# A change to a kernel

A Trainium2 kernel in raw Bass. Each change is traced through the code before it is run; then its result is given, and at the end why.

## The inputs

From the reference program:

~~~python
D_MODEL = 1024
BATCH = 1
SEQ = 256
DEPTH = 2
GRID_W = 64
CTX_LEN = 256
N_HEADS_A = 4
DH_A = 64
DV_A = 2 * DH_A
WIDTH_A = N_HEADS_A * DV_A
N_HEADS_B = 4
DK_B = 64
DV_B = 64
WIDTH_BK = N_HEADS_B * DK_B
WIDTH_B = N_HEADS_B * DV_B
FN_GROUPS = 4
FN_GROUP_DIM = 64
WIDTH_C = FN_GROUPS * FN_GROUP_DIM
MIX_WIDTH = WIDTH_A + WIDTH_B + WIDTH_C
PROJ_SIZES = (WIDTH_A, WIDTH_A, WIDTH_A, WIDTH_BK, WIDTH_BK, WIDTH_BK, WIDTH_B, WIDTH_B, WIDTH_C)
PROJ_WIDTH = 3 * WIDTH_A + 3 * WIDTH_BK + 2 * WIDTH_B + WIDTH_C
D_FF = 2816
CONV_W = 3
Q_BLOCK = 128
CHUNK = 64
ROPE_BASE = 10000.0
EPS = 1e-6
N_MIXERS = 2
CONV_EXPAND = 2
CONV_WIDTH = D_MODEL * CONV_EXPAND
CONV_K = 3
HEAD_DIM = 64
HEADS_PER_GROUP = D_MODEL // HEAD_DIM
DILATED_GROUPS = ((128, 1), (512, 4), (2048, 16))
N_GROUPS = len(DILATED_GROUPS)
ATTN_WIDTH = HEADS_PER_GROUP * HEAD_DIM
QKV_COLS = N_GROUPS * 3 * ATTN_WIDTH
BLOCK = 128
N_BUCKETS = 32
MAX_DISTANCE = 2048
N_CONV_LAYERS = (DEPTH + 1) // 2
def setup_inputs(seed=0):
    out = dict(first_inputs(seed))
    for name, value in second_inputs(seed + 1).items():
        if name != "x":
            out[name + "_2"] = value
    return out
def setup_inputs(seed=0):
    import zlib
    import numpy as np
    out = dict(_drawn_inputs(seed))
    spreads = {}
    factors = {'lam_qk': 4.407,
     'subln_w': 3.04,
     'hgrn_norm_w': 6.316,
     'conv_b': 4.745,
     'attn_norm_2': 2.802,
     'attn_q_gain_2': 6.793,
     'attn_k_gain_2': 6.529}
    for name, (base, spread) in spreads.items():
        noise = np.random.default_rng([zlib.crc32(name.encode()), seed]).standard_normal(out[name].shape)
        drawn = base * np.exp(spread * noise) if base else spread * noise
        out[name] = __import__('jax').numpy.asarray(drawn.astype(out[name].dtype))
    for name, factor in factors.items():
        out[name] = (out[name] * factor).astype(out[name].dtype)
    return out
~~~

## The kernel

This version passes the check below. Parts that the changes do not touch are left out, as marked.

~~~python
import math
from contextlib import ExitStack
import numpy as np
import concourse.bass as bass
from concourse import mybir
F32 = mybir.dt.float32
F32R = mybir.dt.float32r
U8 = mybir.dt.uint8
ALU = mybir.AluOpType
ACT = mybir.ActivationFunctionType
AX = mybir.AxisListType
P = 128
DM = 1024
KT = DM // P
SEQ = 256
NT = 4
# ... lines 17 to 19 left out
DFF = 2816
FT = DFF // P
CEXP = 2048
ET = CEXP // P
NG = 3
# ... lines 25 to 34 stand in the diff
def scan_matrices():
# ... lines 36 to 103 left out
class Signal:
    def __init__(self, sem, keys):
        self.sem = sem
        self.count = {k: i + 1 for i, k in enumerate(keys)}
    def after(self, key):
        return self.count[key]
# ... lines 110 to 115 left out
def program(nc, A, wide_c, mask_c, hot_c, tab_c, out):
# ... lines 117 to 121 left out
    with ctx:
# ... lines 123 to 129 left out
        ht_r = at_top("mixer_scratch", KT * 512, F32, SLOTS * SLOT)
        ht_b = at_top("mixer_scratch_2", KT * 512, F32, SLOTS * SLOT + KT * 512)
        ring_hi = sb("weights_high", HIGH * SLOT, F32R)
        res = sb("residual", NT * DM)
        arena = sb("arena", 12288)
        mg = sb("merge_and_gates", 6144)
# ... lines 136 to 163 left out
        HF = arena[:, 0:FT * 512].rearrange("p (f n) -> p f n", f=FT)
# ... lines 165 to 207 left out
        SE = ht_r[:, 2048:2568].rearrange("p (b n) -> p b n", b=2)
        KD = ht_r[:, 2568:3080].rearrange("p (b n) -> p b n", b=2)
        rope_t = scr[:, 1536:2048].rearrange("p (b n) -> p b n", b=2)
# ... lines 211 to 219 stand in the diff
        n_t = scr[:, 1024:2048].rearrange("p (b n) -> p b n", b=2)
# ... lines 221 to 232 left out
        slot_in = [sem(f"slot_in{i}") for i in range(SLOTS)]
        slot_part = sem("slot_read_part_way")
        read_at, parts_read = [], [0]
        full = sem("psum_full")
# ... lines 237 to 249 left out
        def S(name, keys):
            return Signal(sem(name), keys)
# ... lines 252 to 268 left out
        def units(li):
            out_ = []
# ... lines 271 to 276 stand in the diff
        z_ready = S("z_ready", [u for u in UN if is_full(*u)])
# ... lines 278 to 282 left out
        def att_units(li):
            return [(t, h) for t in (range(NT) if li == 0 else range(2, NT)) for h in range(NH_A)]
# ... lines 285 to 290 left out
        FK = [(li, f) for li in range(DEPTH) for f in range(FT)]
        f_mid = S("ff_centre", [(li, 2 * f2 + j, a) for li in range(DEPTH) for f2 in range(FT // 2) for a in range(2) for j in range(2)])
        f_exp = S("ff_silu", FK)
        f_out = S("ff_product", FK)
# ... lines 295 to 301 left out
        BU = [(h, t) for h in range(NH) for t in range(2)]
# ... lines 303 to 307 left out
        def column(rows_ap, n, halves=False):
            c0 = ncol[0]
            ncol[0] += n
            done = 0
# ... lines 312 to 320 left out
        for li in range(DEPTH):
# ... lines 322 to 343 left out
        def pcol(key, j=0):
# ... lines 345 to 354 left out
        FILL = {"start": [(0, n) for n in range(8)],
                ("w_in", 0): [(0, n) for n in range(8, 20)],
                ("w_up", 0): [(0, n) for n in range(20, 24)] + [(1, n) for n in range(8)],
                ("w_in", 1): [(1, n) for n in range(8, 20)],
# ... lines 359 to 364 stand in the diff
            return FILL[stage][n - 1:n] if n else []
        def plan_ada(li, n):
            by_columns(("ada", li, n), A["w_ada"][li, :, :], 256 * n)
        W_IN = [("qa", 0, 0), ("qa", 1, 256), ("ka", 0, 512), ("ka", 1, 768), ("va", 0, 1024), ("va", 1, 1024),
                ("ihgh", 0, 2304), ("ihgh", 1, 2304), ("qh", 0, 1536), ("uf", 0, 2816), ("zz", 0, 1792), ("zz", 1, 1792)]
        DOWN = [(4 * i, min(4, FT - 4 * i)) for i in range((FT + 3) // 4)]
        for n in range(8):
            plan_ada(0, n)
        for li in range(DEPTH):
# ... lines 374 to 392 left out
        C_IN = (1, 2, 3, 0)
# ... lines 394 to 418 left out
        for li in range(DEPTH):
# ... lines 420 to 430 left out
        def bank(key, n=512):
# ... lines 432 to 436 left out
        def taken_after(key):
            return taken_of(key), group[key] // BANKS + 1
# ... lines 439 to 444 stand in the diff
# ... lines 445 to 447 left out
        def _(pe):
# ... lines 449 to 480 left out
            def norm(N):
                first = True
                for k in range(KT):
                    o = open_group((N, k))
                    for t in norm_tiles(N):
                        if first:
                            pe.wait_ge(scaled.sem, scaled.after((N, t)))
# ... lines 488 to 490 left out
            def wait_normed(N):
                pe.wait_ge(ht_done.sem, ht_done.after((N, KT - 1)))
            def ada(li, n):
                wh, wl = halves(weights(("ada", li, n)), KT)
                o = open_group(("ada", li, n))
                for k in range(KT):
                    pe.matmul(o[0:4, 0:256], cond[:, k, :], wh[:, k, :], start=(k == 0), stop=False)
                    last = pe.matmul(o[0:4, 0:256], cond[:, k, :], wl[:, k, :], start=False, stop=(k == KT - 1))
                last.then_inc(full, 1)
                release()
            def ada_spread(li, n):
                pe.wait_ge(*taken_after(("ada", li, n)))
# ... lines 503 to 535 left out
            def w_in(li):
                live = range(NT) if li == 0 else range(2, NT)
                xcols = slice(0, 512) if li == 0 else slice(256, 512)
                wait_normed(("n1", li))
                n = 0
                def after():
                    for lj in fill(("w_in", li), n):
                        ada(*lj)
                    for lj in spread(("w_in", li), n):
                        ada_spread(*lj)
# ... lines 546 to 583 left out
            def fourier(li):
                streams = (0, 1) if li == 0 else (1,)
                pe.wait_ge(s_wf, 16 * (li + 1))
                for s in streams:
# ... lines 588 to 601 left out
                    pe.wait_ge(*taken_after(("f2", li, s)))
# ... lines 603 to 608 left out
            def hgrn(li):
# ... lines 610 to 632 left out
                def apply(i):
                    d, t = un[i]
                    b = i % 2
                    if is_full(li, i):
# ... lines 637 to 641 left out
                        for lp in range(4):
                            for par in range(2):
                                o = open_group(("S", li, i, lp, par))
                                r = slice(64 * par, 64 * par + 64)
                                for lv in range(2):
                                    level = 2 * lp + lv
                                    for p in range(2):
# ... lines 649 to 651 left out
                                        else:
# ... lines 653 to 660 stand in the diff
                                pe.wait_ge(*taken_after(("SU", li, i - 2)))
                            for p in range(2):
                                h = 2 * p + par
                                last = pe.matmul(o[:, p * 64:(p + 1) * 64], ACC[:, d, par, p, :], IH[:, t, h * 64:(h + 1) * 64],
# ... lines 665 to 679 left out
# ... lines 680 to 686 stand in the diff
# ... lines 687 to 689 left out
            def attention(li):
                au = att_units(li)
# ... lines 692 to 694 left out
                for t in range(NT):
                    pe.wait_ge(*taken_after(("va", li, t)))
                U = len(au)
                for st in range(U + 3):
# ... lines 699 to 713 left out
                    if 0 <= st - 2 < U:
# ... lines 715 to 719 left out
                        for j in range(nj):
                            last = pe.matmul(o[:, 0:P], AT[:, u % 2, j * P:(j + 1) * P], VA[:, j, h * P:(h + 1) * P],
                                             start=(j == 0), stop=(j == nj - 1))
                        last.then_inc(full, 1)
                    if 0 <= st - 3 < U:
                        u = st - 3
# ... lines 726 to 731 stand in the diff
                    pe.wait_ge(*taken_after(("oT", li, u)))
                for p in range(2):
                    pe.wait_ge(*taken_after(("rec", li, p)))
# ... lines 735 to 767 left out
            def ffn(li):
                xcols = slice(0, 512) if li == 0 else slice(256, 512)
                live = range(NT) if li == 0 else range(2, NT)
                norm(("n2", li))
                wait_normed(("n2", li))
# ... lines 773 to 790 left out
            for n in range(9):
                for lj in fill("start", n):
                    ada(*lj)
                for lj in spread("start", n):
                    ada_spread(*lj)
            for li in range(DEPTH):
# ... lines 797 to 804 stand in the diff
            wait_normed(("cn", 0))
            for e in range(ET // 2):
                for q in C_IN:
# ... lines 808 to 821 left out
            wait_normed(("an", 0))
# ... lines 823 to 855 left out
            U = len(BU)
# ... lines 857 to 900 left out
        def _(sp):
            sp.dma_start(wide[:, :], wide_c).then_inc(s_const, 16)
            sp.dma_start(arena[:, 0:2 * LEVELS * P], mask_c).then_inc(s_const, 16)
# ... lines 904 to 907 left out
            for n, (key, src) in enumerate(plan):
                if n >= SLOTS:
                    sp.wait_ge(*read_at[n - SLOTS])
                _, k, m = src.shape
                sp.dma_start(slot(n)[:, 0:k * m].rearrange("p (k n) -> p k n", k=k), src).then_inc(slot_in[n % SLOTS], 16)
# ... lines 913 to 919 left out
        def _(pool):
# ... lines 921 to 925 left out
            def pow_norm(N):
                for t in norm_tiles(N):
# ... lines 928 to 941 stand in the diff
# ... lines 942 to 946 left out
# ... lines 947 to 954 stand in the diff
                pool.wait_ge(res_new.sem, res_new.after(("w_down", li)))
# ... lines 956 to 977 left out
        def _(act):
# ... lines 979 to 984 left out
            def split_next():
                n = next_slot[0]
                if n == len(plan):
                    return
                next_slot[0] += 1
                used = plan[n][1].shape[1] * plan[n][1].shape[2]
                act.wait_ge(slot_in[n % SLOTS], 16 * (n // SLOTS + 1))
                if n >= HIGH:
                    act.wait_ge(*read_at[n - HIGH])
                act.activation(hi_slot(n)[:, 0:used], slot(n)[:, 0:used], ACT.Copy).then_inc(hi_in.sem, 1)
            def norm(N):
                for t in norm_tiles(N):
# ... lines 997 to 1002 left out
                    elif t == norm_tiles(N)[0]:
                        act.wait_ge(res_new.sem, res_new.after({("n2", 0): ("w_out", 0), ("n1", 1): ("w_down", 0), ("n2", 1): ("w_out", 1),
# ... lines 1005 to 1011 left out
                for k in range(KT):
                    act.wait_ge(full, full_after((N, k)))
                    if k >= 2:
                        act.wait_ge(ht_done.sem, ht_done.after((N, k - 2)))
                    x, v = bank((N, k)), n_t[:, k % 2, :]
                    if N[0] in ("n1", "n2"):
                        m = 0 if N[0] == "n1" else 2
                        if 0 in norm_tiles(N):
                            act.activation(v[:, 0:256], x[:, 0:256], ACT.Identity, scale=nscale[:, k, 1:2],
                                           bias=modt[:, N[1], m, k, 1:2]).then_inc(scalar_step, line.one())
                        act.activation(v[:, 256:512], x[:, 256:512], ACT.Identity, scale=nscale[:, k, 0:1],
# ... lines 1023 to 1028 stand in the diff
                act.activation(grow[:, ADA_NO[li, n] % 2, :], bank(key)[0:4, 0:256], ACT.Copy).then_inc(taken_of(key), 1)
            def w_in(li):
                lo = 0 if li == 0 else 256
# ... lines 1032 to 1038 left out
                for n, (name, h, _) in enumerate(W_IN):
# ... lines 1040 to 1053 left out
                    elif name == "qh":
                        for p in range(2):
                            evict(("qh", li, p), QH[:, p, lo:512], 512 - lo)
# ... lines 1057 to 1066 stand in the diff
                act.wait_ge(scalar_step, line.n)
# ... lines 1068 to 1081 left out
                        act.activation(BG[:, t, :], BG[:, t, :], ACT.Ln, bias=1.0).then_inc(b_soft.sem, 1)
# ... lines 1083 to 1088 stand in the diff
                    for f in range(2):
                        evict(("f1", li, s, f), FS[:, f, :], 512)
                    evict(("f2", li, s), YT4, 512)
# ... lines 1092 to 1095 left out
            def hgrn(li):
                def gates(i):
                    b = i % 2
                    if is_full(li, i):
                        for p in range(2):
                            for hf in range(2):
                                key = ("E", li, i, p, hf)
                                act.wait_ge(full, full_after(key))
                                if i >= 2 and is_full(li, i - 2):
                                    act.wait_ge(full, full_after(("O", li, i - 2, 1)))
                                act.activation(XE[b][:, p, 4 * hf:4 * hf + 4, :],
                                                         bank(key).rearrange("p (l n) -> p l n", l=4), ACT.Exp).then_inc(taken_of(key), 1)
                    if i < 6:
                        key = ("suf", li, i)
                        act.wait_ge(full, full_after(key))
                        if i >= 2:
                            act.wait_ge(*taken_after(("SU", li, i - 2)))
                        act.activation(SE[:, b, 0:258], bank(key, 258), ACT.Exp).then_inc(taken_of(key), 1)
                gates(0)
# ... lines 1115 to 1125 stand in the diff
                lam_init = 0.8 - 0.6 * math.exp(-0.3 * li)
                for st in range(U + 3):
                    if st < U:
                        u = st
                        t, h = au[u]
# ... lines 1131 to 1147 left out
                    if 0 <= st - 2 < U:
# ... lines 1149 to 1155 left out
                        act.activation(ON[:, u % 2, :], bank(("av", li, u), P), ACT.Square,
                                       scale=1.0 / math.sqrt(128.0), accum_out=ossq[:, b]).then_inc(o_sq.sem, 1)
                    if 0 <= st - 3 < U:
                        u = st - 3
                        t, h = au[u]
# ... lines 1161 to 1166 stand in the diff
                    act.wait_ge(full, full_after(last_read))
                elif n >= 2:
                    act.wait_ge(*read_at[item[FS_KEYS[FS_KEYS.index(key) - 2]]])
                act.activation(HH[:, b:b + nrow, lo:lo + X.shape[2]], X[:, r0:r0 + nrow, :], ACT.Copy).then_inc(part_hi.sem, 1)
            def ffn(li):
# ... lines 1172 to 1177 stand in the diff
                            f = 2 * f2 + j
                            if f2:
                                act.wait_ge(f_out.sem, f_out.after((li, f - 2)))
                            key = ("u", li, f, a)
# ... lines 1182 to 1199 stand in the diff
                evict(("cols", c), cols[:, c * P:c * P + n], n)
            act.wait_ge(*taken_after(("cols", 0)))
# ... lines 1202 to 1209 stand in the diff
            for li in range(DEPTH):
# ... lines 1211 to 1223 stand in the diff
            norm(("cn", 0))
            for e2 in range(ET // 2):
                for q in C_IN:
                    for j in range(2):
                        e = 2 * e2 + j
# ... lines 1229 to 1231 left out
                        if q == 1:
                            if e >= 2:
                                act.wait_ge(c_out.sem, c_out.after(e - 2))
# ... lines 1235 to 1245 stand in the diff
                for key in four:
# ... lines 1247 to 1255 left out
            for g, a, j in A_IN:
# ... lines 1257 to 1275 left out
                    pend = []
# ... lines 1277 to 1283 stand in the diff
                    h, t = BU[u]
# ... lines 1285 to 1304 left out
        def _(dve):
            line = Line()
            next_slot = [0]
            def split_next():
                n = next_slot[0]
                if n == len(plan):
                    return
                next_slot[0] += 1
                used = plan[n][1].shape[1] * plan[n][1].shape[2]
                dve.wait_ge(hi_in.sem, hi_in.after(split_keys[n]))
                dve.tensor_tensor(slot(n, ring_lo)[:, 0:used], slot(n)[:, 0:used], hi_slot(n)[:, 0:used], ALU.subtract).then_inc(lo_in.sem, 1)
            def norm(N):
                m = {"n1": 0, "n2": 2}.get(N[0])
                if m is not None:
                    dve.tensor_scalar(nscale, modt[:, N[1], m + 1, :, :], 1.0, None, ALU.add).then_inc(vector_step, line.one())
# ... lines 1320 to 1323 left out
                for t in norm_tiles(N):
                    dve.wait_ge(row_scale.sem, row_scale.after((N, t)))
                    if N == ("fn", 0):
                        if t == 2:
                            dve.wait_ge(s_fw, 16)
                        done = vector_step if t == 2 else res_new.sem
                        dve.scalar_tensor_tensor(RES[:, t, :], RES[:, t, :], rstd[:, t:t + 1], GB[:, 0, :],
                                                 ALU.mult, ALU.mult).then_inc(done, line.one() if t == 2 else 1)
# ... lines 1332 to 1335 left out
                lo = 0 if 0 in norm_tiles(N) else 256
                for k in range(KT):
                    v = n_t[:, k % 2, lo:512]
                    dve.wait_ge(*taken_after((N, k)))
# ... lines 1340 to 1345 stand in the diff
                if sec in GATES:
                    if q == 0:
                        seen_gb[0] += 32 if li == 0 else 16
                        dve.wait_ge(s_gb, seen_gb[0])
                    for s in range(2 if li == 0 else 1):
                        k2 = ("gb", li, n, s)
                        dve.wait_ge(full, full_after(k2))
                        d = GB[:, s, q * 256:(q + 1) * 256]
                        dve.tensor_tensor(d, bank(k2, 256), d, ALU.add).then_inc(taken_of(k2), 1)
                else:
                    m = {0: 0, 1: 1, 3: 2, 4: 3}[sec]
                    key = ("mc", li, n)
                    dve.wait_ge(full, full_after(key))
                    c0 = col["b_ada", li] + 2 * n
                    bb = cols[:, c0:c0 + 2].unsqueeze(2).to_broadcast([P, 2, 2])
                    dve.tensor_tensor(modt[:, li, m, 2 * q:2 * q + 2, :], bank(key, 4).rearrange("p (k s) -> p k s", s=2), bb,
                                      ALU.add).then_inc(taken_of(key), 1)
                    dve.wait_ge(*taken_after(key))
            def w_in(li):
                if li:
# ... lines 1366 to 1370 left out
                    dve.wait_ge(vector_step, line.n)
# ... lines 1372 to 1378 stand in the diff
                                dve.wait_ge(full, full_after(key))
                                b = hd % 2
                                dve.tensor_tensor(rope_t[:, b, :], bank(key, 256), sinT, ALU.mult).then_inc(vector_step, line.one())
# ... lines 1382 to 1392 stand in the diff
                for t in range(NT):
# ... lines 1394 to 1396 left out
                    done = vector_step if li else g_ready.sem
                    dve.scalar_tensor_tensor(GL[:, t, :], z, 0.0, SP[:, t, :], ALU.min,
                                             ALU.subtract).then_inc(done, line.one() if li else 1)
# ... lines 1400 to 1409 left out
                if li:
                    dve.wait_ge(vector_step, line.n)
# ... lines 1412 to 1417 stand in the diff
                    d, t = un[i]
                    b = i % 2
                    if is_full(li, i):
# ... lines 1421 to 1445 left out
                def apply(i):
                    d, t = un[i]
                    b = i % 2
                    if is_full(li, i):
                        for lp in range(4):
                            dve.wait_ge(full, full_after(("S", li, i, lp, 1)))
                            for lv in range(2):
# ... lines 1453 to 1461 left out
# ... lines 1462 to 1467 stand in the diff
                            o = OREC[:, t, :].rearrange("p (q a n) -> p q a n", q=2, a=2)[:, :, par, :]
# ... lines 1469 to 1496 left out
# ... lines 1497 to 1503 stand in the diff
                for t in live:
# ... lines 1505 to 1508 left out
# ... lines 1509 to 1514 stand in the diff
# ... lines 1515 to 1517 left out
# ... lines 1518 to 1523 stand in the diff
                lam_init = 0.8 - 0.6 * math.exp(-0.3 * li)
                for st in range(U + 3):
                    if st < U:
                        u = st
                        t, h = au[u]
                        n = 256 if t < 2 else 512
                        b = u % 2
                        for c in range(2):
                            dve.wait_ge(full, full_after(("s", li, u, c)))
# ... lines 1533 to 1538 stand in the diff
                        dve.reciprocal(arec[:, b, :], asum[:, b, :]).then_inc(vector_step, line.one())
                        dve.wait_ge(vector_step, line.n)
                        dve.tensor_tensor(arec[:, b, 1:2], arec[:, b, 1:2], neglam[:, li:li + 1], ALU.mult).then_inc(vector_step, line.one())
                        dve.tensor_scalar(E2[:, b, 0, 0:n], E2[:, b, 0, 0:n], arec[:, b, 0:1], None, ALU.mult).then_inc(vector_step, line.one())
                        dve.wait_ge(vector_step, line.n)
                        dve.scalar_tensor_tensor(E2[:, b, 0, 0:n], E2[:, b, 1, 0:n], arec[:, b, 1:2],
                                                                       E2[:, b, 0, 0:n], ALU.mult, ALU.add).then_inc(a_ready.sem, 1)
                    if 0 <= st - 2 < U:
                        u = st - 2
                        b = u % 2
# ... lines 1549 to 1554 stand in the diff
                    dve.wait_ge(full, full_after(key))
                    r = RES[:, t, c * 512:(c + 1) * 512]
                    if not gated:
                        dve.tensor_tensor(r, bank(key), r, ALU.add).then_inc(taken_of(key), 1)
                        continue
# ... lines 1560 to 1568 left out
            def split_rows(X, key, n, r0, nrow, lo):
                b = 4 * (n % 2)
                dve.wait_ge(part_hi.sem, part_hi.after(key))
                c = slice(lo, lo + X.shape[2])
                dve.tensor_tensor(HL[:, b:b + nrow, c], X[:, r0:r0 + nrow, :], HH[:, b:b + nrow, c], ALU.subtract).then_inc(part_lo.sem, 1)
            def ffn(li):
                norm(("n2", li))
                lo = 0 if li == 0 else 256
                live = range(NT) if li == 0 else range(2, NT)
                w = 512 - lo
                ns = w // 256
                def conv(f, a):
# ... lines 1581 to 1584 left out
                    dve.scalar_tensor_tensor(o3[:, :, 1:256], u3[:, :, 0:255], pcol(("cw", li, 0), a * FT + f),
                                             o3[:, :, 1:256], ALU.mult, ALU.add).then_inc(vector_step, line.one())
                    dve.wait_ge(vector_step, line.n)
# ... lines 1588 to 1609 stand in the diff
                add_out(("w_down", li), live, 1, True, res_new)
            dve.wait_ge(s_const, 32)
            dve.tensor_copy(masks[:, :], arena[:, 0:2 * LEVELS * P]).then_inc(s_mask, 1)
            dve.memset(EPS_COL, EPS).then_inc(s_eps, 1)
            dve.wait_ge(s_small, 16 * len(small_ins))
            for li in range(DEPTH):
                for a in range(2):
                    dve.tensor_tensor_reduce(out=lam_tmp, in0=lam_rows[:, li, 2 * a, :], in1=lam_rows[:, li, 2 * a + 1, :],
# ... lines 1618 to 1625 stand in the diff
# ... lines 1626 to 1634 left out
            for n in range(9):
                for lj in fill("start", n):
                    split_next()
                for lj in spread("start", n):
                    ada(*lj)
# ... lines 1640 to 1647 stand in the diff
                    split_rows(MT[:, :, lo:512], ("w_out", li, 0, r0), n, r0, 4, lo)
# ... lines 1649 to 1656 stand in the diff
            norm(("cn", 0))
            for e2 in range(ET // 2):
                for q in C_IN:
                    for j in range(2):
# ... lines 1661 to 1673 left out
                        if q == 0:
                            dve.wait_ge(*taken_after(("c", e, 3)))
                            dve.wait_ge(full, full_after(key))
# ... lines 1677 to 1686 stand in the diff
            dve.wait_ge(full, full_after("vec"))
            dve.tensor_copy(vec, bank("vec")[0:NG * NH, 0:384]).then_inc(taken_of("vec"), 1)
            norm(("an", 0))
# ... lines 1690 to 1699 left out
            for g, a, j in A_IN:
# ... lines 1701 to 1710 left out
# ... lines 1711 to 1717 stand in the diff
# ... lines 1718 to 1789 left out
~~~

## The check

Each version is built for the chip and then run in the instruction-level simulator with its race detector on. The run must end, and the outputs must be finite and agree with the reference within bounds. A version can fail by a data race, a semaphore race, a deadlock, NaN or inf, wrong values, a read of memory that it has not written, or a refusal by the build. The simulator fills memory that was never written with NaN and refuses most reads of bytes that still belong to an earlier tile.

## Change 1, to the kernel above

~~~diff
--- before.py
+++ after.py
@@ -25,10 +25,10 @@
 NH = 16
 LEVELS = 8
 BANKS = 8
-SLOTS = 4
+SLOTS = 3
 SLOT = KT * 256
 SMALL = 364
-HIGH = 2
+HIGH = 3
 NEG = -1.0e30
 def level_block(level):
     return 2 ** (level - 1)
@@ -211,9 +211,9 @@
         FS = ht_r[:, 0:1024].rearrange("p (f n) -> p f n", f=2)
         YT4 = ht_r[:, 1024:1536].rearrange("p (f n) -> p f n", f=2)
         wf = scr[:, 3072:3584].rearrange("p (f n) -> p f n", f=2)
-        E2 = ht_r[:, 0:2048].rearrange("p (b c n) -> p b c n", b=2, c=2)
-        AT = ht_r[:, 2048:3072].rearrange("p (b n) -> p b n", b=2)
-        ON = ht_r[:, 3072:3328].rearrange("p (b n) -> p b n", b=2)
+        E2 = ht_b[:, 2048:4096].rearrange("p (b c n) -> p b c n", b=2, c=2)
+        AT = arena[:, 6144:7168].rearrange("p (b n) -> p b n", b=2)
+        ON = ht_r[:, 3080:3336].rearrange("p (b n) -> p b n", b=2)
         wo_t = scr[:, 0:1024].rearrange("p (b n) -> p b n", b=2)
         grow = mg[0:4, 3584:4096].rearrange("p (b n) -> p b n", b=2)
         cond = cond_t[:, :].rearrange("p (k s) -> p k s", k=KT)
@@ -271,6 +271,7 @@
             for f, b in ((0, 1), (1, 0), (2, 3), (3, 2)):
                 out_ += [(0, f), (1, b)]
             return out_
+        HGRN_STEPS = 20
         UN = [(li, i) for li in range(DEPTH) for i in range(8)]
         def is_full(li, i):
             return li == 0 or i >= 4
@@ -359,6 +360,8 @@
                 ("w_up", 1): [(1, n) for n in range(20, 24)]}
         def fill(stage, n):
             return FILL[stage][n:n + 1]
+        def owed(N):
+            return {"n1": 2 * N[1], "n2": 2, "cn": 2, "an": 2}[N[0]]
         def spread(stage, n):
             if stage[0] == "w_in" and n in (9, 10):
                 return FILL[stage][8:10] if n == 9 else []
@@ -439,6 +442,15 @@
         def backwards(ap):
             *dims, (step, count) = ap.ap
             return bass.AP(tensor=ap.tensor, offset=ap.offset + step * (count - 1), ap=[*[list(d) for d in dims], [-step, count]])
+        def weave(hgrn_steps, att_steps, total):
+            done = 0
+            for n, _ in enumerate(hgrn_steps):
+                while done < total * (n + 1) // HGRN_STEPS:
+                    next(att_steps)
+                    done += 1
+            assert n + 1 == HGRN_STEPS and done == total
+        def mixer_steps(li):
+            return len(att_units(li)) + 3
         def cols_of(t):
             return slice(t * P, (t + 1) * P)
         def stream_of(t):
@@ -653,8 +665,11 @@
                                             zk_ = zq_ = XE[b][r, p, level - 1, :]
                                         last = pe.matmul(o[:, c:c + P], zk_, zq_, start=True, stop=True)
                                 last.then_inc(full, 1)
+                    yield
+                    if is_full(li, i):
                         for par in range(2):
                             o = open_group(("O", li, i, par))
+                            r = slice(64 * par, 64 * par + 64)
                             r = slice(64 * par, 64 * par + 64)
                             pe.wait_ge(*taken_after(("S", li, i, 3, par)))
                             if i >= 2:
@@ -680,7 +695,11 @@
                 for i in range(8):
                     if i + 1 < 8:
                         gates(i + 1)
-                    apply(i)
+                    yield from apply(i)
+                    yield
+                for _ in range(4):
+                    yield
+            def merge_rec(li):
                 for p in range(2):
                     o = open_group(("rec", li, p))
                     for t in (range(NT) if li == 0 else range(2, NT)):
@@ -726,6 +745,7 @@
                         pe.wait_ge(*taken_after(("av", li, u)))
                         o = open_group(("oT", li, u))
                         pe.transpose(o[:, 0:P], ON[:, u % 2, :], ident).then_inc(full, 1)
+                    yield
             def w_out(li):
                 live = range(NT) if li == 0 else range(2, NT)
                 for u in range(len(att_units(li))):
@@ -797,8 +817,8 @@
                 norm(("n1", li))
                 w_in(li)
                 fourier(li)
-                hgrn(li)
-                attention(li)
+                weave(hgrn(li), attention(li), mixer_steps(li))
+                merge_rec(li)
                 w_out(li)
                 ffn(li)
             norm(("cn", 0))
@@ -928,14 +948,24 @@
                     pool.wait_ge(squared.sem, squared.after((N, t)))
                     root(rstd[:, t:t + 1], ssq[:, t:t + 1]).then_inc(row_scale.sem, 1)
             def hgrn_roots(li):
+                for _ in range(16):
+                    yield
                 for t in (range(NT) if li == 0 else range(2, NT)):
                     pool.wait_ge(rec_sum.sem, rec_sum.after((li, t)))
                     root(hrstd[:, t, :], hssq[:, t, :]).then_inc(og_exp.sem, 1)
+                for _ in range(4):
+                    yield
             def att_roots(li):
-                for u in range(len(att_units(li))):
+                U = len(att_units(li))
+                for st in range(U + 3):
+                    u = st - 2
+                    if not 0 <= u < U:
+                        yield
+                        continue
                     pool.wait_ge(o_sq.sem, o_sq.after((li, u)))
                     b = slice(u % 2, u % 2 + 1)
                     root(orstd[:, b], ossq[:, b]).then_inc(o_rs.sem, 1)
+                    yield
             def gate_bias(li, g):
                 row = A["b_ada"][li, (2 + 3 * g) * DM:(3 + 3 * g) * DM]
                 for s in range(2 if li == 0 else 1):
@@ -947,8 +977,7 @@
             pool.dma_start(wf, A["w_fnet"][0, :, :].rearrange("(f p) n -> p f n", p=P)).then_inc(s_wf, 16)
             for li in range(DEPTH):
                 pow_norm(("n1", li))
-                hgrn_roots(li)
-                att_roots(li)
+                weave(hgrn_roots(li), att_roots(li), mixer_steps(li))
                 pool.wait_ge(res_new.sem, res_new.after(("w_out", li)))
                 gate_bias(li, 1)
                 pow_norm(("n2", li))
@@ -1023,6 +1052,8 @@
                                        bias=modt[:, N[1], m, k, 0:1]).then_inc(taken_of((N, k)), 1)
                     else:
                         act.activation(v[:, 256:512], x[:, 256:512], ACT.Copy, scale=pcol(N, k)).then_inc(taken_of((N, k)), 1)
+                for n in range(owed(N)):
+                    split_next()
             def ada(li, n):
                 key = ("ada", li, n)
                 act.wait_ge(full, full_after(key))
@@ -1057,10 +1088,11 @@
                     elif name == "uf":
                         for t in (range(NT) if li == 0 else range(2, NT)):
                             evict(("uf", li, t), UF[:, t, :], 256)
-                    split_next()
                     for lj in fill(("w_in", li), n):
                         ada(*lj)
-                        split_next()
+                    if n < len(W_IN) - 1:
+                        for _ in range(2):
+                            split_next()
                 for t in range(NT):
                     act.wait_ge(full, full_after(("zz", li, t)))
                     act.activation(SP[:, t, :], bank(("zz", li, t)), ACT.Abs).then_inc(scalar_step, line.one())
@@ -1083,6 +1115,8 @@
                 for t in range(NT):
                     act.wait_ge(*taken_after(("zz", li, t)))
                     act.activation(KTOK[:, t, :], KTOK[:, t, :], ACT.Exp).then_inc(k_ready.sem, 1)
+                for _ in range(2):
+                    split_next()
             def fourier(li):
                 act.wait_ge(g_ready.sem, g_ready.after((li, NT - 1)))
                 for s in ((0, 1) if li == 0 else (1,)):
@@ -1115,11 +1149,17 @@
                 for i in range(8):
                     if i + 1 < 8:
                         gates(i + 1)
+                    yield
+                    yield
+                for _ in range(4):
+                    yield
+            def merge_rec(li):
                 for p in range(2):
                     key = ("rec", li, p)
                     lo = 0 if li == 0 else 256
                     act.wait_ge(full, full_after(("rec", li, 1)))
                     act.activation(MT[:, 4 + p, lo:512], bank(key)[:, lo:512], ACT.Copy).then_inc(taken_of(key), 1)
+                act.wait_ge(*taken_after(("rec", li, 1)))
             def attention(li):
                 au = att_units(li)
                 U = len(au)
@@ -1161,6 +1201,7 @@
                         act.wait_ge(full, full_after(("oT", li, u)))
                         act.activation(MT[:, h, cols_of(t)], bank(("oT", li, u), P), ACT.Copy,
                                                            scale=pcol(("subln", li))).then_inc(taken_of(("oT", li, u)), 1)
+                    yield
             def split_rows(X, key, n, r0, nrow, lo, last_read=None):
                 b = 4 * (n % 2)
                 if n == 0 and last_read is not None:
@@ -1172,6 +1213,11 @@
                 norm(("n2", li))
                 lo = 0 if li == 0 else 256
                 w = 512 - lo
+                keys = [(("w_down", li, c, r0), r0, nrow) for c in range(2) for r0, nrow in DOWN]
+                def part_rows(n):
+                    key, r0, nrow = keys[n]
+                    act.wait_ge(f_out.sem, f_out.after((li, r0 + nrow - 1)))
+                    split_rows(HF[:, :, lo:512], key, n, r0, nrow, lo, ("u", li, FT - 1, 1))
                 for f2 in range(FT // 2):
                     for a in range(2):
                         for j in range(2):
@@ -1182,18 +1228,21 @@
                             act.wait_ge(full, full_after(key))
                             act.activation(FC[:, j, a, 0:w], bank(key, w), ACT.Identity, scale=pcol(("cw", li, 1), a * FT + f),
                                            bias=pcol(("cb", li), a * FT + f)).then_inc(f_mid.sem, 1)
-                        split_next()
                         for lj in fill(("w_up", li), 2 * f2 + a):
                             ada(*lj)
                             split_next()
+                        if 2 * f2 + a < FT - 1:
+                            split_next()
+                    if 2 * f2 + 2 == FT:
+                        for n in range(2):
+                            part_rows(n)
                     for j in range(2):
                         f = 2 * f2 + j
                         act.wait_ge(*taken_after(("u", li, f, 0)))
                         act.activation(FC[:, j, 2, 0:w], FC[:, j, 0, 0:w], ACT.Silu).then_inc(f_exp.sem, 1)
-                keys = [(("w_down", li, c, r0), r0, nrow) for c in range(2) for r0, nrow in DOWN]
-                for n, (key, r0, nrow) in enumerate(keys):
-                    act.wait_ge(f_out.sem, f_out.after((li, r0 + nrow - 1)))
-                    split_rows(HF[:, :, lo:512], key, n, r0, nrow, lo, ("u", li, FT - 1, 1))
+                split_next()
+                for n in range(2, 2 * len(DOWN)):
+                    part_rows(n)
                     split_next()
             for c in range((NCOL + P - 1) // P):
                 n = min(P, NCOL - c * P)
@@ -1202,8 +1251,8 @@
             act.activation(csil.rearrange("p s k -> p (s k)"), cols[:, 0:16], ACT.Silu).then_inc(s_silu, 1)
             act.wait_ge(lam_sum, 2 * DEPTH)
             act.activation(lam2, lam2, ACT.Exp).then_inc(lam_exp, 1)
-            split_next()
-            split_next()
+            for n in range(HIGH):
+                split_next()
             for n in range(8):
                 ada(0, n)
                 split_next()
@@ -1211,13 +1260,13 @@
                 norm(("n1", li))
                 w_in(li)
                 fourier(li)
-                hgrn(li)
-                attention(li)
+                weave(hgrn(li), attention(li), mixer_steps(li))
+                merge_rec(li)
                 act.wait_ge(*taken_after(("oT", li, len(att_units(li)) - 1)))
                 for n, r0 in enumerate((0, 4)):
                     lo = 0 if li == 0 else 256
                     split_rows(MT[:, :, lo:512], ("w_out", li, 0, r0), n, r0, 4, lo)
-                for n in range(4):
+                for n in range(2):
                     split_next()
                 ffn(li)
             norm(("fn", 0))
@@ -1235,11 +1284,13 @@
                             act.activation(CC[:, j, 0, :], bank(key, 256), ACT.Copy).then_inc(taken_of(key), 1)
                         if q == 3:
                             act.activation(CC[:, j, 1, :], bank(key, 256), ACT.Silu).then_inc(taken_of(key), 1)
-                    split_next()
+                    if (e2, q) != (ET // 2 - 1, C_IN[-1]):
+                        split_next()
             for n, (c, (r0, nrow)) in enumerate([(c, part) for c in range(2) for part in C_OUT]):
                 act.wait_ge(c_out.sem, c_out.after(r0 + nrow - 1))
                 split_rows(YC, ("c_out", c, r0), n, r0, nrow, 256, ("c", ET - 1, 0))
-                split_next()
+                if n:
+                    split_next()
             norm(("an", 0))
             pend = []
             def scales_of(four):
@@ -1277,7 +1328,8 @@
                 elif j % 2:
                     for t in range(2):
                         evict(("v2", g, j // 2, t), V2[:, g, t, j // 2 * 512:(j // 2 + 1) * 512], 512)
-                split_next()
+                if (g, j) != ("z", 3):
+                    split_next()
             for st in range(len(BU) + 1):
                 if st < len(BU):
                     u = st
@@ -1340,6 +1392,8 @@
                     dve.tensor_copy(HH[:, k, lo:512], v).then_inc(vector_step, line.one())
                     dve.wait_ge(vector_step, line.n)
                     dve.tensor_tensor(HL[:, k, lo:512], v, HH[:, k, lo:512], ALU.subtract).then_inc(ht_done.sem, 1)
+                for n in range(owed(N)):
+                    split_next()
             seen_gb = [0]
             def ada(li, n):
                 key, sec, q = ("ada", li, n), n // 4, n % 4
@@ -1372,7 +1426,9 @@
                     dve.tensor_tensor(lb_rows[:, 0, :], lb_rows[:, 1, :], lb_rows[:, 0, :], ALU.subtract).then_inc(vector_step, line.one())
                     dve.wait_ge(vector_step, line.n)
                 for n, (name, h, _) in enumerate(W_IN):
-                    if name == "va" and h == 0:
+                    for lj in spread(("w_in", li), n):
+                        ada(*lj)
+                    if n == 3:
                         for name2, X in (("qa", QA), ("ka", KA)):
                             for hd in range(NH_A):
                                 key = ("rot", name2, li, hd)
@@ -1382,11 +1438,9 @@
                                 dve.tensor_tensor(X[:, hd, 256:512], X[:, hd, 256:512], cosT, ALU.mult).then_inc(vector_step, line.one())
                                 dve.wait_ge(vector_step, line.n)
                                 dve.tensor_tensor(X[:, hd, 256:512], X[:, hd, 256:512], rope_t[:, b, :], ALU.add).then_inc(taken_of(key), 1)
-                    split_next()
-                    for lj in fill(("w_in", li), n):
-                        split_next()
-                    for lj in spread(("w_in", li), n):
-                        ada(*lj)
+                    if n < len(W_IN) - 1:
+                        for _ in range(2):
+                            split_next()
                 for lj in spread(("w_in", li), len(W_IN)):
                     ada(*lj)
                 dve.wait_ge(full, full_after(("zz", li, NT - 1)))
@@ -1412,6 +1466,8 @@
                     for t in range(NT):
                         dve.wait_ge(b_soft.sem, b_soft.after((li, t)))
                         dve.tensor_tensor(GL[:, t, :], GL[:, t, :], BG[:, t, :], ALU.add).then_inc(g_ready.sem, 1)
+                for _ in range(2):
+                    split_next()
             def hgrn(li):
                 un = units(li)
                 def gates(i):
@@ -1462,6 +1518,8 @@
                                 dve.wait_ge(vector_step, line.n)
                             for par in range(2):
                                 dve.wait_ge(*taken_after(("S", li, i, lp, par)))
+                    yield
+                    if is_full(li, i):
                         for par in range(2):
                             key = ("O", li, i, par)
                             dve.wait_ge(full, full_after(key))
@@ -1497,7 +1555,8 @@
                 for i in range(8):
                     if i + 1 < 8:
                         gates(i + 1)
-                    apply(i)
+                    yield from apply(i)
+                    yield
                 live = range(NT) if li == 0 else range(2, NT)
                 for par in range(2):
                     dve.wait_ge(*taken_after(("O", li, 7, par)))
@@ -1509,6 +1568,7 @@
                     dve.wait_ge(vector_step, line.n)
                     dve.tensor_reduce(hssq[:, t, :], tf.rearrange("p (h n) -> p h n", h=4), AX.X, ALU.add).then_inc(rec_sum.sem, 1)
                     dve.wait_ge(rec_sum.sem, rec_sum.after((li, t)))
+                yield
                 for t in live:
                     o = OREC[:, t, :]
                     o4 = o.rearrange("p (h n) -> p h n", h=4)
@@ -1518,6 +1578,10 @@
                     dve.tensor_tensor(o4, o4, hw[:, li, :].unsqueeze(1).to_broadcast([P, 4, 64]), ALU.mult).then_inc(vector_step, line.one())
                     dve.wait_ge(vector_step, line.n)
                     dve.tensor_tensor(o, o, GH[:, t, :], ALU.mult).then_inc(rec_ready.sem, 1)
+                    if t % 2:
+                        yield
+                for _ in range(3 - len(live) // 2):
+                    yield
             def attention(li):
                 au = att_units(li)
                 U = len(au)
@@ -1533,6 +1597,11 @@
                             dve.tensor_reduce(arec[:, b, c:c + 1], bank(("s", li, u, c), n), AX.X, ALU.max).then_inc(vector_step, line.one())
                         dve.wait_ge(vector_step, line.n)
                         dve.tensor_scalar(amax[:, b, :], arec[:, b, :], -0.125, None, ALU.mult).then_inc(a_max.sem, 1)
+                    if 0 <= st - 1 < U:
+                        u = st - 1
+                        t, h = au[u]
+                        n = 256 if t < 2 else 512
+                        b = u % 2
                         dve.wait_ge(a_max.sem, a_max.after((li, u)))
                         for c in range(2):
                             dve.wait_ge(*taken_after(("s", li, u, c)))
@@ -1549,6 +1618,7 @@
                         dve.wait_ge(o_rs.sem, o_rs.after((li, u)))
                         dve.tensor_scalar(ON[:, b, :], bank(("av", li, u), P), orstd[:, b:b + 1],
                                                               1.0 - lam_init, ALU.mult, ALU.mult).then_inc(taken_of(("av", li, u)), 1)
+                    yield
             def add_out(name, live, c, gated, signal=None):
                 for i, t in enumerate(live):
                     key = (*name, c, t)
@@ -1588,22 +1658,30 @@
                     dve.scalar_tensor_tensor(o3[:, :, 0:255], u3[:, :, 1:256], pcol(("cw", li, 2), a * FT + f),
                                              o3[:, :, 0:255], ALU.mult, ALU.add).then_inc(taken_of(key), 1)
                     dve.wait_ge(*taken_after(key))
+                keys = [(("w_down", li, c, r0), r0, nrow) for c in range(2) for r0, nrow in DOWN]
+                def part_rows(n):
+                    key, r0, nrow = keys[n]
+                    split_rows(HF[:, :, lo:512], key, n, r0, nrow, lo)
                 for f2 in range(FT // 2):
                     for a in range(2):
                         for j in range(2):
                             conv(2 * f2 + j, a)
-                        split_next()
+                        for lj in spread(("w_up", li), 2 * f2 + a):
+                            ada(*lj)
                         for lj in fill(("w_up", li), 2 * f2 + a):
                             split_next()
-                        for lj in spread(("w_up", li), 2 * f2 + a):
-                            ada(*lj)
+                        if 2 * f2 + a < FT - 1:
+                            split_next()
+                    if 2 * f2 + 2 == FT:
+                        for n in range(2):
+                            part_rows(n)
                     for j in range(2):
                         f = 2 * f2 + j
                         dve.wait_ge(f_exp.sem, f_exp.after((li, f)))
                         dve.tensor_tensor(HF[:, f, lo:512], FC[:, j, 2, 0:w], FC[:, j, 1, 0:w], ALU.mult).then_inc(f_out.sem, 1)
-                keys = [(("w_down", li, c, r0), r0, nrow) for c in range(2) for r0, nrow in DOWN]
-                for n, (key, r0, nrow) in enumerate(keys):
-                    split_rows(HF[:, :, lo:512], key, n, r0, nrow, lo)
+                split_next()
+                for n in range(2, 2 * len(DOWN)):
+                    part_rows(n)
                     split_next()
                     if n == len(DOWN) + 2:
                         add_out(("w_down", li), live, 0, True)
@@ -1618,8 +1696,8 @@
                                              scale=1.0, scalar=0.0, op0=ALU.mult, op1=ALU.add,
                                              accum_out=lam2[:, li, a:a + 1]).then_inc(lam_sum, 1)
                     dve.wait_ge(lam_sum, 2 * li + a + 1)
-            split_next()
-            split_next()
+            for n in range(HIGH):
+                split_next()
             dve.wait_ge(lam_exp, 1)
             for li in range(DEPTH):
                 dve.tensor_tensor(neglam[:, li:li + 1], lam2[:, li, 1:2], lam2[:, li, 0:1], ALU.subtract).then_inc(vector_step, line.one())
@@ -1640,8 +1718,7 @@
             for li in range(DEPTH):
                 norm(("n1", li))
                 w_in(li)
-                hgrn(li)
-                attention(li)
+                weave(hgrn(li), attention(li), mixer_steps(li))
                 live = range(NT) if li == 0 else range(2, NT)
                 lo = 0 if li == 0 else 256
                 for n, r0 in enumerate((0, 4)):
@@ -1649,8 +1726,6 @@
                 for n in range(2):
                     split_next()
                 add_out(("w_out", li), live, 0, True)
-                for n in range(2):
-                    split_next()
                 add_out(("w_out", li), live, 1, True, res_new)
                 ffn(li)
             norm(("fn", 0))
@@ -1677,10 +1752,12 @@
                             dve.tensor_tensor(s_, bank(key, 256), s_, ALU.mult).then_inc(taken_of(key), 1)
                             dve.wait_ge(*taken_after(key))
                             dve.tensor_tensor(YC[:, e, :], s_, cv, ALU.mult).then_inc(c_out.sem, 1)
-                    split_next()
+                    if (e2, q) != (ET // 2 - 1, C_IN[-1]):
+                        split_next()
             for n, (c, (r0, nrow)) in enumerate([(c, part) for c in range(2) for part in C_OUT]):
                 split_rows(YC, ("c_out", c, r0), n, r0, nrow, 256)
-                split_next()
+                if n:
+                    split_next()
                 if n == len(C_OUT) + 2:
                     add_out(("c_out",), (2, 3), 0, False)
             add_out(("c_out",), (2, 3), 1, False)
@@ -1711,7 +1788,8 @@
                 elif a == 2 and j == 0:
                     scale(pend)
                     pend = []
-                split_next()
+                if (g, j) != ("z", 3):
+                    split_next()
             for st in range(len(BU) + 2):
                 if st < len(BU):
                     u = st
~~~

### Trace

**Step 1. The hunks in order.**
- Constants: `SLOTS` 4→3, `HIGH` 2→3.
- Views: `E2` to `ht_b[2048:4096]`, `AT` to `arena[6144:7168]`, `ON` to `ht_r[3080:3336]`.
- New `HGRN_STEPS`, `owed`, `weave`, `mixer_steps`.
- PE: `hgrn` and `attention` become generators, and `rec` transposes move to `merge_rec`.
- Pool: `hgrn_roots` and `att_roots` become generators.
- ACT: split calls move in `norm`, `w_in`, `ffn`, `c`, `c_out`, `A_IN`; generators; `merge_rec` with one new wait; `part_rows`.
- DVE: the same split moves; rope moves to `n == 3`; `spread` goes before splits; E2 normalisation moves to `st - 1`.

**Step 2. Do the generators yield the right counts?** `weave` asserts 20 hgrn steps. PE: eight trips of one yield in `apply` and one after, 16, plus 4 = 20. The yield in `apply` stands outside `is_full`, so layer 1's units 0–3 also yield. ACT: 8×2+4 = 20. Pool: 16+4 = 20. DVE: 16, one after `rec_sum`, then `if t % 2: yield` (two in layer 0, one in layer 1), then `3 - len(live) // 2` (one, two): 20 in both. Attention gives U+3 yields: 19 and 11. At n=19, `total * 20 // 20` equals the total. The asserts hold.

**Step 3. Is the interleave the same on every engine?** Layer 0: n=0 draws 19//20=0 attention steps, n=1 draws 1, then one each. Hgrn step 2i on PE is gates(i+1) and the S groups; step 2i+1 is O onward. DVE splits at the same point (`yield` between the S loop and the O loop), and ACT does its gates in step 2i. Pool's `hgrn_roots` wakes at index 16, where DVE issues `rec_sum`; DVE's use of the roots follows the next yield, index 17. Pool waits for all `rec_sum` before its yield, and DVE produces all of them before its own. No backward edge.

**Step 4. Can eight banks jam?** S uses 8 groups, a whole round. A round completes only if earlier groups are taken without a later PE group. In attention step st, `s` is taken by ACT at st, `av` by DVE at st (through o_sq of ACT and o_rs of Pool, both at st), `oT` by ACT at st. All lie before the next hgrn step on their queues, so PE's wait is met.

**Step 5. Does the moved DVE block starve PE?** `a_max` for u is raised at st=u; `a_ready` for u now at st=u+1, after the max of u+1. PE's `av` is at st-2 and `oT` at st-3; the transposes of E2 lie in the left-out lines, with st-1 the only place that fits the stagger. At st=1: PE issues s(1), DVE takes max(1), then normalises unit 0 with `wait_ge(*taken_after(("s", li, u, c)))`, met by ACT's st=0 exps. No cycle. `arec[b]` holds max(0), is overwritten by the reciprocal at st=1, while max(1) uses the other half; max(2) at st=2 comes after. `amax[b]` for u=2 is written after DVE has waited for the exps of u=0. Last trip st=U+2 does nothing in the two first blocks.

**Step 6. Do the moved views collide with hgrn data?** `KD` ends at 3080 and `SE` at 2568, so `ON` at 3080 clears both. XE, ACC and the arena layout are left out; no printed line puts hgrn data in `ht_b[2048:4096]` or `arena[6144:7168]`. The first E2 write waits on `s`, issued by PE after the w_in matmuls that read the normed halves. At the far end, ACT waits for the last `oT` before `split_rows`, and DVE writes HL after `part_hi`.

**Step 7. Ring hazards.** ACT writes hi slot n after `read_at[n-3]`; DVE writes lo slot n after `hi_in(n)`, so the same bound covers its 3 slots. SP refills after `read_at[n-3]`, which PE reaches only after both halves existed. All three agree.

**Step 8. Split counts, layer 0.** Start: 3+8 = 11 splits, 8 consumed: three ahead, ACT and DVE alike. w_in, with chunk n then its fill taken as the plan order (that part is left out): splits 11+2n and 12+2n need items 8+2n and 9+2n, already read. Chunk 11 adds none; two follow at the end: 35 splits, 32 consumed. If w_out is four items, 32–35, splits 35 and 36 need 32 and 33, which need only row parts 0 and 1. `owed` n2 adds 37, 38.

**Step 9. DVE order inside w_in.** At n=9 `spread` serves entries 8 and 9; entry 9 is item 27, and DVE has split 0–28. Rope at n=3 comes with 17 splits, 0–16. Would PE need item 17 before rotating? PE's rotation is in lines 546–583, left out. Items 14 and 15 (ka and its fill) and 16 (va) are ready, so a rotation anywhere before va's fill is served.

**Step 10. ffn.** w_up layer 0 has 34 items from 36; at step m ACT waits for u and the fill, then splits at most up to 40+2m, needing item 37+2m, just read. At m=21 no split; `part_rows(0)` and `(1)` wait for f=3 and f=7 and for the last `u` in `full`. PE needs item 69 for that; 0–71 are split. DVE has done its convs before its own `part_rows`, and ACT does its parts before Silu, so neither waits on the other's later work. Then split 72; at n the split is 71+n, needing 68+n, the item that `split_rows` awaited. It ends one ahead; `owed` n1 for layer 1 restores three.

**Step 11. Tail.** Is `owed(("fn", 0))` a KeyError? The owed loop follows the k loop, which reads `bank((N, k))`; PE is shown opening no fn group, so the passing code must leave earlier. cn adds 2; 31 splits for 32 items leave two; c_out splits B+1+n, needing B+n-2, matched by its part wait. It leaves one; an adds two. What follows z is left out, and it meets two ahead, as HIGH=2 had.

**Step 12. merge_rec.** ACT's `wait_ge(*taken_after(("rec", li, 1)))` covers both copies, ScalarE being FIFO, before `split_rows` reads `MT[:, 4:8]`. The wait replaces the cover that the final `oT` used to give.

**Step 13. Weighing.** Nothing printed fails. The riskiest new access is E2 in `ht_b[2048:4096]`, live beside hgrn; its write is closed against w_in by the `s` wait, but its hgrn neighbours are unseen. The next risk is the rope position. A pass is forecast, with a race or deadlock as the remaining chance.

Verdict before the run: it passes the check (chance of passing: 75 in 100).

### Result

The version passed the check.

## Why change 1 passed

A near version failed with a data race:

~~~text
RaceCondition: Single-core race (core 0)
READ(merge_and_gates) without proper synchronization with prior op WRITE(merge_and_gates) which is Activation instruction #251, but this READ is only synchronized with Activation instructions through #250.
Prior Instruction I-13368 : ACT Activation wait:S[psum_full]>=313 out=[dt.float32@merge_and_gates_set+2048:[[6144, 128], [1, 512]]] in=[dt.float32@acc_set+3584:[[4096, 128], [1, 512]], 0, 1, 0] func=ActivationFunctionType.Copy  update:S[psum_taken7]++1
[cut]
~~~

From that version to this one:

~~~diff
--- before.py
+++ after.py
@@ -1160,4 +1160,5 @@
                     act.wait_ge(full, full_after(("rec", li, 1)))
                     act.activation(MT[:, 4 + p, lo:512], bank(key)[:, lo:512], ACT.Copy).then_inc(taken_of(key), 1)
+                act.wait_ge(*taken_after(("rec", li, 1)))
             def attention(li):
                 au = att_units(li)
~~~

The place that the near version shows breaking is the moved merge of the recurrent half. Before the change, ACT copied `rec` into `MT[:, 4 + p, lo:512]` at the end of `hgrn`, ahead of all attention copies. The wait on the last `oT`, just before `split_rows`, therefore also covered those earlier copies. `merge_rec` now runs after attention, so the last `oT` copy precedes the `rec` copies in ACT's order, and the wait on it no longer covers them. The added `act.wait_ge(*taken_after(("rec", li, 1)))` restores the cover.

The near version lacks only that line. Its message names the write at `merge_and_gates_set+2048` from `acc_set+3584`, 512 wide: row 4 of `MT`, so `p=0` in layer 0. It is Activation #251, while the read is synchronized through #250, likely the last `oT` copy. The reader is not printed; it is likely ACT's `split_rows` with `r0=4`, whose input starts at that row.

The message shows that the checker wants a read ordered behind the completion of the write; if the reader is ACT, as inferred above, that holds even on one engine. The skill's page on the Vector engine agrees for trn2: a same-engine read-after-write without a semaphore can be stale, including a ScalarE accumulator output read as the next op's `scale`. One wait on the second copy also covers the first, since the checker counts instructions "through" a number. The pass settles nothing about a chip.

The trace in hindsight. The forecast was right. Step 12 decided it: it saw that the new wait "replaces the cover that the final `oT` used to give", which is what the near version's race shows. Recounted: 20 yields, 19 and 11 attention steps, splits 0–71 before split 72, and one item ahead after `w_down`. Steps 5, 6, 8, 9 and 11 leaned on left-out lines; the pass settles the E2 and AT placement, the rope position, the `fn` lookup and the tail count for the simulator. Step 13 ranked E2 as riskiest, though the `rec` wait was the place the near run shows breaking.

To carry over. When a copy moves past the instruction whose completion a later reader waits for, check that the reader is still ordered behind the completion of the moved copy, even if both run on one engine.
